# A change to a kernel

A Trainium2 kernel in Tile for eight cores. Each change is traced through the code before it is run; then its result is given, and at the end why.

## The inputs

From the reference program:

~~~python
D_MODEL = 1024
BATCH = 1
SEQ = 1024
DEPTH = 1
GRID_W = 64
Q_BLOCK = 128
ROPE_THETA = 10000.0
EPS = 1e-6
H_A = 8
QK_NOPE = 64
QK_ROPE = 32
V_DIM_A = 64
Q_LORA = 256
KV_LORA = 128
H_B = 8
KV_B = 2
HD_B = 64
D_FF = 4 * D_MODEL
PLE_DIM = 256
IN_SPLITS = [Q_LORA, KV_LORA + QK_ROPE, H_B * HD_B, KV_B * HD_B, KV_B * HD_B, D_MODEL, D_MODEL]
D_IN = sum(IN_SPLITS)
kernel_name = "hybrid_mla_axial_gqa_gated_block"
_drawn_inputs = setup_float32
def setup_float32(seed: int = 0) -> dict:
    key = jax.random.key(0)
    ks = jax.random.split(key, 24)
    f32 = jnp.float32
    def w(k, shape, fan_in):
        return jax.random.normal(k, shape, f32) * (fan_in ** -0.5)
    def gain(k, shape):
        return 1.0 + 0.05 * jax.random.normal(k, shape, f32)
    L = DEPTH
    return {
        "x": jax.random.normal(ks[0], (BATCH, SEQ, D_MODEL), f32),
        "p": jax.random.normal(ks[1], (DEPTH, BATCH, SEQ, PLE_DIM), f32),
        "g_mix": gain(ks[2], (L, D_MODEL)),
        "w_in": w(ks[3], (L, D_MODEL, D_IN), D_MODEL),
        "g_qa": gain(ks[4], (L, Q_LORA)),
        "w_qb": w(ks[5], (L, Q_LORA, H_A * (QK_NOPE + QK_ROPE)), Q_LORA),
        "g_kva": gain(ks[6], (L, KV_LORA)),
        "w_kvb": w(ks[7], (L, KV_LORA, H_A * (QK_NOPE + V_DIM_A)), KV_LORA),
        "g_qn": gain(ks[8], (L, HD_B)),
        "g_kn": gain(ks[9], (L, HD_B)),
        "w_oa": w(ks[10], (L, H_A * V_DIM_A, D_MODEL), H_A * V_DIM_A),
        "w_ob": w(ks[11], (L, H_B * HD_B, D_MODEL), H_B * HD_B),
        "w_o": w(ks[12], (L, D_MODEL, D_MODEL), D_MODEL),
        "g_mlp": gain(ks[13], (L, D_MODEL)),
        "w_up": w(ks[14], (L, D_MODEL, D_FF), D_MODEL),
        "w_down": w(ks[15], (L, D_FF, D_MODEL), D_FF),
        "g_ple": gain(ks[16], (L, D_MODEL)),
        "w_ple_gate": w(ks[17], (L, D_MODEL, D_MODEL), D_MODEL),
        "w_ple": w(ks[18], (L, PLE_DIM, D_MODEL), PLE_DIM),
        "g_final": gain(ks[19], (D_MODEL,)),
    }
def setup_float32(seed=0):
    import zlib
    import numpy as np
    out = dict(_drawn_inputs(seed))
    spreads = {}
    factors = {'g_mix': 8.0,
     'g_qa': 8.0,
     'g_kva': 8.0,
     'g_qn': 8.0,
     'g_kn': 8.0,
     'g_ple': 200.0,
     'g_mlp': 5.852,
     'p': 3.418,
     'w_ple_gate': 4.874,
     'w_ple': 3.408}
    for name, (base, spread) in spreads.items():
        noise = np.random.default_rng([zlib.crc32(name.encode()), seed]).standard_normal(out[name].shape)
        drawn = base * np.exp(spread * noise) if base else spread * noise
        out[name] = __import__('jax').numpy.asarray(drawn.astype(out[name].dtype))
    for name, factor in factors.items():
        out[name] = (out[name] * factor).astype(out[name].dtype)
    return out
def setup_inputs():
    return {k: jnp.asarray(v).astype(jnp.bfloat16) for k, v in setup_float32(0).items()}
~~~

## The kernel

This version passes the check below. Parts that the changes do not touch are left out, as marked.

~~~python
import numpy as np
import concourse.bass as bass
import concourse.tile as tile
from concourse import mybir
from concourse.libnrt import (
    PhysicalAddress,
    get_dma_mask_from_physical,
    logical_to_physical_core_id,
)
P = 128
S = 1024
D = 1024
NT = 8
F32 = mybir.dt.float32
F16 = mybir.dt.float16
BF16 = mybir.dt.bfloat16
ALU = mybir.AluOpType
ACTF = mybir.ActivationFunctionType
AX = mybir.AxisListType
EPS = 1e-6
SCALE_A = 96.0 ** -0.5
SCALE_B = 64.0 ** -0.5
GROUPS = [list(range(8))]
AXES = ("core_a", "core_b", "hbm")
def input_shard_spec():
    return {
        "x": (None, AXES, None),
        "p": (None, None, AXES, None),
        "w_up": (None, None, "hbm"),
        "w_down": (None, "hbm", None),
    }
# ... lines 32 to 35 left out
    def cs(pos):
        a = pos.astype(np.float32)[:, None] * inv[None, :]
        return np.cos(a), np.sin(a)
    c1, s1 = cs(t)
    cr, sr = cs(t // 64)
    cc, sc = cs(t % 64)
# ... lines 42 to 45 left out
def kernel(tc, ins, outs):
# ... lines 47 to 52 left out
    id16_d = nc.inline_tensor(np.eye(P, dtype=np.float16), name="id16")
    pid = nc.sync.partition_id()
    from contextlib import ExitStack
    with ExitStack() as es:
        E = mybir.EngineType
        es.enter_context(tc.manual_schedule(engines={E.PE, E.Activation, E.DVE, E.SP, E.Pool}))
        const = es.enter_context(tc.sbuf_pool(name="const", bufs=1))
        act = es.enter_context(tc.sbuf_pool(name="act", bufs=1))
        wk = es.enter_context(tc.sbuf_pool(name="wk", bufs=2))
        ring = es.enter_context(tc.sbuf_pool(name="ring", bufs=10))
        attn_es = es.enter_context(ExitStack())
        attn = attn_es.enter_context(tc.sbuf_pool(name="attn", bufs=1))
        ps = attn_es.enter_context(tc.psum_pool(name="ps", bufs=2))
        def big():
            return ps.tile([P, 1024], F32, name="big", tag="big")
        def mm(name="mm"):
            return ps.tile([P, 512], F32, name=name, tag="mm")
        def tp(dt=F16):
            return ps.tile([P, 1024], dt, name="tp", tag="tp", bufs=1)
        def ops():
            return ps.tile([P, 512], F32, name="o", tag="o", bufs=1)
        x_sb = act.tile([P, D], BF16, name="x_sb")
        nc.scalar.dma_start(out=x_sb[:], in_=x_in[:, :])
        def bcast(name, src, n, eng):
            t = const.tile([P, n], BF16, name=name)
            eng.dma_start(out=t[:], in_=src.partition_broadcast(P))
            return t
        g_mix = bcast("g_mix", ins["g_mix"][0], D, nc.scalar)
        id16 = const.tile([P, P], F16, name="id16s")
        nc.scalar.dma_start(out=id16[:], in_=id16_d[:, :])
        warm = const.tile([P, 512], BF16, name="warm")
        nc.vector.memset(warm[:], 0.0)
        warm2 = const.tile([P, 1], F32, name="warm2")
        nc.scalar.activation(warm2[:], warm[:, 0:1], ACTF.Exp)
        tab = const.tile([P, 192], F32, name="tab")
        nc.sync.dma_start(out=tab[:], in_=tab_d[bass.ds(pid * P, P), :])
        def w_cols(src, lo, n):
            t = ring.tile([P, 8, n], BF16, name="w", tag="w")
            nc.sync.dma_start(
                out=t[:], in_=src[:, lo : lo + n].rearrange("(k p) n -> p k n", p=P)
            )
            return t
        def w_rows(src, lo, nk):
            t = ring.tile([P, nk, D], BF16, name="w", tag="w")
            nc.sync.dma_start(
                out=t[:],
                in_=src[lo * P : (lo + nk) * P, :].rearrange("(k p) n -> p k n", p=P),
            )
            return t
        w_kv = ring.tile([P, 8, 416], BF16, name="w", tag="w")
        w_in_r = w_in.rearrange("(k p) n -> p k n", p=P)
        nc.sync.dma_start(out=w_kv[:, :, 0:160], in_=w_in_r[:, :, 256:416])
        nc.sync.dma_start(out=w_kv[:, :, 160:416], in_=w_in_r[:, :, 928:1184])
        g_kn = bcast("g_kn", ins["g_kn"][0], 64, nc.sync)
        g_kva = bcast("g_kva", ins["g_kva"][0], 128, nc.sync)
        w_kvb = const.tile([P, 1024], BF16, name="w_kvb")
        nc.sync.dma_start(out=w_kvb[:], in_=ins["w_kvb"][0])
        w_qB = w_cols(w_in, 416, 512)
        g_qn = bcast("g_qn", ins["g_qn"][0], 64, nc.sync)
        w_ql = w_cols(w_in, 0, 256)
        g_qa = bcast("g_qa", ins["g_qa"][0], 256, nc.sync)
        w_qb = const.tile([P, 2, 768], BF16, name="w_qb")
        nc.sync.dma_start(
            out=w_qb[:], in_=ins["w_qb"][0].rearrange("(k p) n -> p k n", p=P)
        )
        mhalf = const.tile([P, 8], F32, name="mhalf")
        nc.gpsimd.memset(mhalf[:], -0.5)
        kvt = attn.tile([P, 4, P], F16, name="kvt")
        nc.gpsimd.memset(kvt[:, 1, :], 0.0)
        nc.gpsimd.memset(kvt[:, 1, 0:1], 1.0)
        nc.gpsimd.memset(kvt[:, 1, 96:97], 1.0)
        nc.gpsimd.memset(kvt[:, 2:4, 64:128], 0.0)
        nc.gpsimd.memset(kvt[:, 2:4, 64:65], 1.0)
        payB = attn.tile([P, 386], F16, name="payB")
        nc.gpsimd.memset(payB[:, 320:321], 1.0)
        nc.gpsimd.memset(payB[:, 385:386], 1.0)
        payK = attn.tile([P, 8, P], F16, name="payK")
        payV = attn.tile([P, 8, 65], F16, name="payV")
        nc.gpsimd.memset(payV[:, :, 64:65], 1.0)
        idb = const.tile([P, P], BF16, name="idb")
        h2P = act.tile([P, 8, P], BF16, name="h2P")
        f_in = act.tile([P, D], BF16, name="f_in")
        qtA = attn.tile([P, 8, P], F16, name="qtA")
        nc.gpsimd.memset(qtA[:], 0.0)
        qtB = attn.tile([P, 8, P], F16, name="qtB")
# ... lines 138 to 142 left out
        def fold(g, sc, name):
            cg = const.tile([P, 64], F32, name=name + "c")
            sg = const.tile([P, 64], F32, name=name + "s")
# ... lines 146 to 157 left out
        def rsqrt(ss, n, k=1, name="r"):
            ms = wk.tile([P, k], F32, name="ms", tag="ms%d" % k)
            nc.vector.tensor_scalar(
                ms[:], ss, 1.0 / n, EPS, op0=ALU.mult, op1=ALU.add
            )
            r = act.tile([P, k], F32, name=name)
            nc.gpsimd.tensor_tensor(r[:], ms[:], mhalf[:, :k], ALU.pow)
            return r
        gat = act.tile([P, 2, 8, 512], BF16, name="gat")
        nc.vector.memset(gat[:], 0.0)
        ss0 = act.tile([P, 1], F32, name="ss0")
        h = attn.tile([P, D], F16, name="h")
        nc.scalar.activation(h[:], x_sb[:], ACTF.Square, accum_out=ss0[:])
        r0 = rsqrt(ss0[:], D, name="r0")
        nc.vector.scalar_tensor_tensor(
            h[:], x_sb[:], r0[:], g_mix[:], op0=ALU.mult, op1=ALU.mult
        )
        def transpose_halves(src, dst, dt, ident):
            for hh in range(2):
                pt = (
                    ps.tile([P, 512], dt, name="o", tag="o", bufs=1)
                    if hh else ps.tile([P, 512], dt, name="tp", tag="tp", bufs=1)
                )
                for k in range(4):
                    c = (4 * hh + k) * P
                    nc.tensor.transpose(pt[:, k * P : (k + 1) * P], src[:, c : c + P], ident[:])
                ptv = pt[:].rearrange("p (k t) -> p k t", k=4)
                if hh:
                    nc.scalar.copy(dst[:, 4:8, :], ptv)
                else:
                    nc.vector.tensor_copy(dst[:, 0:4, :], ptv)
        def keep_warm(n):
            wp = big()
            for _ in range(n):
                nc.tensor.matmul(wp[:, 0:512], warm[:, 0:P], warm[:], start=True, stop=True)
        keep_warm(13)
        hT = attn.tile([P, 8, P], F16, name="hT")
        transpose_halves(h, hT, F16, id16)
        cgk, sgk = fold(g_kn, 1.0, "fk")
        tabq = const.tile([P, 64], F32, name="tabq")
        nc.vector.tensor_scalar_mul(tabq[:], tab[:, 0:64], SCALE_A)
        def proj(dst, hTt, w, n, lo=0, kk=8, k0=0, start=True, stop=True):
            for k in range(kk):
                nc.tensor.matmul(
                    dst, hTt[:, k0 + k, :], w[:, k, lo : lo + n],
                    start=start and k == 0, stop=stop and k == kk - 1,
                )
        zx = mm("zx")
        zy = mm("zy")
        zq = ps.tile([P, 512], F32, name="o", tag="o", bufs=1)
        zqB = big()
        for k in range(8):
            nc.tensor.matmul(zx[:, 0:160], hT[:, k, :], w_kv[:, k, 128:288], start=k == 0, stop=k == 7)
# ... lines 211 to 217 left out
        sq = wk.tile([P, 512], BF16, name="sq", tag="sq")
        ssc = act.tile([P, 3], F32, name="ssc")
# ... lines 220 to 231 left out
        rc = act.tile([P, 3], F32, name="rc")
        nc.gpsimd.tensor_scalar_add(rc[:], ssc[:], EPS)
        nc.gpsimd.tensor_tensor(rc[:], rc[:], mhalf[:, 0:3], ALU.pow)
        w_kk = const.tile([P, 512], BF16, name="w_kk")
# ... lines 236 to 239 left out
        t1 = wk.tile([P, 128], F32, name="t1k", tag="t1k")
        t2 = wk.tile([P, 128], F32, name="t2k", tag="t2k")
        t3 = wk.tile([P, 32], F32, name="t3", tag="t3")
        t4 = wk.tile([P, 32], F32, name="t4", tag="t4")
# ... lines 244 to 257 left out
        for t in range(2):
            nc.vector.tensor_tensor(
                t4[:, 16 * t : 16 * t + 16], zpe[:, 16 - 16 * t : 32 - 16 * t],
                s1[:, 16 * t : 16 * t + 16], ALU.mult,
            )
        nc.vector.tensor_add(t1[:], t1[:], t2[:])
# ... lines 264 to 269 left out
        nc.vector.scalar_tensor_tensor(
            kvt[:, 0, :], zy[:, 0:128], rc[:, 0:1], g_kva[:], op0=ALU.mult, op1=ALU.mult
        )
        ptk = ps.tile([P, 512], F16, name="mm", tag="mm")
        for i in (1, 2, 3):
            nc.tensor.transpose(ptk[:, i * P : (i + 1) * P], kvt[:, i, :], id16[:])
        ptc = tp()
        nc.tensor.transpose(ptc[:, 0:P], kvt[:, 0, :], id16[:])
        nc.vector.tensor_copy(payB[:, 0:256], ptk[:, 256:512])
        ckT = attn.tile([P, P], F16, name="ckT")
        nc.vector.tensor_copy(ckT[:], ptc[:, 0:P])
        everyB = attn.tile([P, 8, 386], F16, name="everyB")
        kA = [attn.tile([P, 8, 4, P], F16, name="kA%d" % i) for i in range(2)]
        vA = attn.tile([P, 8, 8, 65], F16, name="vA")
        def after(d, inst):
            tc.add_manual_dep(
                d.ins, inst.ins.name,
                mybir.DependencyInfo(mybir.DependencyClass.Sync, mybir.DependencyReason.DATA),
                reason="exchange first",
            )
        cc = es.enter_context(tc.collective(
            replica_groups=GROUPS,
            shared_outs=[everyB[:], kA[0][:], vA[:], kA[1][:], h2P[:], f_in[:], gat[:]],
            sems=10,
        ))
        cc.remote_dma_broadcast_einops(
            everyB[:], payB[:], remote_sem=cc.sems[0], repeat="R p f -> S p R f"
        )
        proj(zqB[:, 0:512], hT, w_qB, 512)
        sq3 = wk.tile([P, 512], F32, name="sq3", tag="pr", bufs=3)
        pKv = payK[:].rearrange("p (e o) t -> p e o t", o=2)
        for o in range(2):
            lo = 64 - 64 * o
            nc.scalar.copy(
                pKv[lo : lo + 64, :, o, :],
                ptk[lo : lo + 64, P : 2 * P].unsqueeze(1).to_broadcast([64, 4, P]),
            )
        nc.scalar.activation(sq3[:], zqB[:, 0:512], ACTF.Square, scale=0.125)
        cgq, sgq = fold(g_qn, SCALE_B, "fq")
        ssB = act.tile([P, 8], F32, name="ssB")
        nc.vector.tensor_reduce(
            ssB[:], sq3[:].rearrange("p (h d) -> p h d", h=8), axis=AX.X, op=ALU.add
        )
        rB = act.tile([P, 8], F32, name="rB")
        nc.gpsimd.tensor_scalar_add(rB[:], ssB[:], EPS)
        nc.gpsimd.tensor_tensor(rB[:], rB[:], mhalf[:, 0:8], ALU.pow)
        b1 = wk.tile([P, 512], F32, name="b1", tag="pr", bufs=3)
        b2 = wk.tile([P, 512], F32, name="b2", tag="pr", bufs=3)
# ... lines 318 to 346 left out
        for i, (dst, src) in enumerate((
            (kA[0][:].rearrange("p r h t -> p r (h t)"), payK[:, 0:4, :].rearrange("p h t -> p (h t)")),
            (vA[:].rearrange("p r h t -> p r (h t)"), payV[:].rearrange("p h t -> p (h t)")),
            (kA[1][:].rearrange("p r h t -> p r (h t)"), payK[:, 4:8, :].rearrange("p h t -> p (h t)")),
        )):
# ... lines 352 to 356 left out
        ssq = act.tile([P, 1], F32, name="ssq")
        sq2 = wk.tile([P, 512], BF16, name="sq", tag="sq")
# ... lines 359 to 361 left out
        rq = act.tile([P, 1], F32, name="rq")
# ... lines 363 to 374 left out
        cq = attn.tile([P, 256], F16, name="cq")
# ... lines 376 to 378 left out
        qTB = attn.tile([P, 8, P], F16, name="qTB")
        nc.vector.tensor_copy(qTB[:], ptB[:].rearrange("p (k t) -> p k t", k=8))
        nc.gpsimd.tensor_copy(idb[:], id16[:])
        for sem, t in zip(cc.sems[0:4], (everyB, kA[0], vA, kA[1])):
            cc.wait_inc(sem, 16, acquire=[t[:]])
        w_g = []
        for j in range(4):
            t = ring.tile([P, 8, 512], BF16, name="w", tag="w")
# ... lines 387 to 393 left out
        p_sb = act.tile([P, 256], BF16, name="p_sb")
        nc.sync.dma_start(out=p_sb[:], in_=p_in[:, :])
        w_ple = const.tile([P, 2, D], BF16, name="w_ple")
# ... lines 397 to 403 left out
        g_ple = bcast("g_ple", ins["g_ple"][0], D, nc.sync)
        g_fin = bcast("g_fin", ins["g_final"][:], D, nc.sync)
        tq1 = wk.tile([P, 8, 32], F32, name="tq1", tag="tq1")
        tq2 = wk.tile([P, 8, 32], F32, name="tq2", tag="tq2")
        qTA = attn.tile([P, 8, P], F16, name="qTA")
        qa = []
        def latent_proj():
            ptq = tp()
            for k in range(2):
                nc.tensor.transpose(ptq[:, k * P : (k + 1) * P], cq[:, k * P : (k + 1) * P], id16[:])
            cqT = attn.tile([P, 2, P], F16, name="cqT")
            nc.scalar.copy(cqT[:], ptq[:, 0:256].rearrange("p (k t) -> p k t", k=2))
            for hh in range(2):
                t = mm("qa")
                proj(t[:, 0:384], cqT, w_qb, 384, lo=384 * hh, kk=2)
                qa.append(t)
        def latent_q(b):
            qav = qa[b][:, 0:384].rearrange("p (h d) -> p h d", h=4)
            qtv = qtA[:, 4 * b : 4 * b + 4, :].rearrange("p (e o) d -> p e o d", o=2)
            zr = qav[:, :, 64:96]
            nc.vector.tensor_tensor(
                tq1[:, 4 * b : 4 * b + 4, :], zr,
                tabq[:, 0:32].unsqueeze(1).to_broadcast([P, 4, 32]), ALU.mult,
            )
            for t in range(2):
                nc.vector.tensor_tensor(
                    tq2[:, 4 * b : 4 * b + 4, 16 * t : 16 * t + 16],
                    zr[:, :, 16 - 16 * t : 32 - 16 * t],
                    tabq[:, 32 + 16 * t : 48 + 16 * t].unsqueeze(1).to_broadcast([P, 4, 16]),
                    ALU.mult,
                )
            for o in range(2):
                src = qav.rearrange("p (e o) d -> p e o d", o=2)[:, :, o, 0:64]
                nc.scalar.activation(
                    qtv[:, :, o, 64 * o : 64 * o + 64], src, ACTF.Copy, scale=SCALE_A
                )
                nc.gpsimd.tensor_add(
                    qtv[:, :, o, 64 - 32 * o : 96 - 32 * o],
                    tq1[:, 4 * b : 4 * b + 4, :].rearrange("p (e o) d -> p e o d", o=2)[:, :, o, :],
                    tq2[:, 4 * b : 4 * b + 4, :].rearrange("p (e o) d -> p e o d", o=2)[:, :, o, :],
                )
        def latent_qT():
            pt = tp()
            for k in range(8):
                nc.tensor.transpose(pt[:, k * P : (k + 1) * P], qtA[:, k, :], id16[:])
            nc.scalar.copy(qTA[:], pt[:].rearrange("p (k t) -> p k t", k=8))
        tg = act.tile([P, 2048], F16, name="tg")
        def gate(j):
            zg = mm("zg")
            proj(zg[:], hT, w_g[j], 512)
            sl = slice(512 * j, 512 * j + 512)
            nc.scalar.activation(tg[:, sl], zg[:], ACTF.Tanh, scale=0.5)
            nc.gpsimd.tensor_scalar(tg[:, sl], tg[:, sl], 0.5, 0.5, op0=ALU.mult, op1=ALU.add)
        pw = act.tile([P, D], F32, name="pw")
        NH = 16
# ... lines 459 to 461 left out
        qT = [qTB[:, h_, :] for h_ in range(8)] + [qTA[:, h_, :] for h_ in range(8)]
        def keys(i, lo, n):
            if i < 8:
                c = P * (i // 4)
                return everyB[:, lo : lo + n, c : c + P] if n > 1 else everyB[:, lo, c : c + P]
            hd = i - 8
            t = kA[hd // 4]
            return t[:, lo : lo + n, hd % 4, :] if n > 1 else t[:, lo, hd % 4, :]
        def vals(i, k):
            if i < 8:
                c = 256 + 65 * (i // 4)
                return everyB[:, k, c : c + 65]
            return vA[:, k, i - 8, :]
        q2s, prs = {}, {}
        o_cur = [None]
        oT = act.tile([P, 8, P], F16, name="oT")
        def scores(i):
            s_ = big()
            for hh in range(2):
                nc.tensor.matmul(
                    s_[:, 512 * hh : 512 * hh + 512], qT[i], keys(i, 4 * hh, 4),
                    start=True, stop=True,
                )
            t, hd, col = qtok[i]
            nc.vector.tensor_reduce(
                t[:, hd, col : col + 1], s_[:], axis=AX.X, op=ALU.max, negate=True
            )
        def shifted_q(i):
            t, hd, col = qtok[i]
            pt = tp()
            nc.tensor.transpose(pt[:, 0:P], t[:, hd, :], id16[:])
            q2 = wk.tile([P, P], F16, name="q2", tag="q2", bufs=3)
            nc.vector.tensor_copy(q2[:], pt[:, 0:P])
            q2s[i] = q2
        def probs(i):
            q2 = q2s.pop(i)
            pr = wk.tile([P, 8, P], F16, name="pr", tag="pr", bufs=3)
            for half in range(2):
                st = mm("st")
                for k in range(4):
                    nc.tensor.matmul(
                        st[:, P * k : P * k + P], keys(i, 4 * half + k, 1), q2[:],
                        start=True, stop=True,
                    )
                nc.scalar.activation(
                    pr[:, 4 * half : 4 * half + 4, :],
                    st[:].rearrange("p (k t) -> p k t", k=4), ACTF.Exp,
                )
            prs[i] = pr
        def values(i):
            pr = prs.pop(i)
            if i % 4 == 0:
                o_cur[0] = ops()
            o_ps = o_cur[0]
            c = 65 * (i % 4)
            for k in range(8):
                nc.tensor.matmul(
                    o_ps[:, c : c + 65], pr[:, k, :], vals(i, k), start=k == 0, stop=k == 7
                )
            if i % 4 == 3:
                grp = i // 4
                ov = o_ps[:, 0:260].rearrange("p (h d) -> p h d", h=4)
                rl = act.tile([P, 4], F32, name="rl%d" % grp)
                nc.vector.reciprocal(rl[:].unsqueeze(2), ov[:, :, 64:65])
                o_sb = act.tile([P, 256], F16, name="o_sb%d" % grp)
                nc.vector.tensor_tensor(
                    o_sb[:].rearrange("p (h d) -> p h d", h=4), ov[:, :, 0:64],
                    rl[:].unsqueeze(2).to_broadcast([P, 4, 64]), ALU.mult,
                )
                done.append((grp, o_sb))
        def flush():
            while done:
                grp, o_sb = done.pop(0)
                pt = tp()
                for k in range(2):
                    nc.tensor.transpose(
                        pt[:, k * P : (k + 1) * P], o_sb[:, k * P : (k + 1) * P], id16[:]
                    )
                nc.scalar.copy(
                    oT[:, 2 * grp : 2 * grp + 2, :],
                    pt[:, 0:256].rearrange("p (k t) -> p k t", k=2),
                )
        done = []
        fill = {
            0: latent_proj, 1: lambda: (latent_q(0), latent_q(1)), 3: latent_qT,
            8: lambda: gate(0), 16: lambda: gate(1), 17: lambda: gate(2), 18: lambda: gate(3),
        }
        for i in range(NH + 3):
            if i < NH:
                scores(i)
            if 0 <= i - 1 < NH:
                shifted_q(i - 1)
            if 0 <= i - 2 < NH:
                probs(i - 2)
            if i == NH:
                flush()
            if 0 <= i - 3 < NH:
                values(i - 3)
            if i in fill:
                fill[i]()
        flush()
        attn_es.close()
        late = es.enter_context(tc.sbuf_pool(name="late", bufs=1, reuse_waits="tile"))
        psl = es.enter_context(tc.psum_pool(name="psl", bufs=6, reuse_waits="tile"))
        def bank(name="bank"):
            return psl.tile([P, 512], F32, name=name, tag="bank")
        def transpose_half(src, dst, hh, dt, ident):
            pt = psl.tile([P, 512], dt, name="tpl", tag="tpl", bufs=2)
            for k in range(4):
                c = (4 * hh + k) * P
                nc.tensor.transpose(pt[:, k * P : (k + 1) * P], src[:, c : c + P], ident[:])
            ptv = pt[:].rearrange("p (k t) -> p k t", k=4)
            if hh:
                nc.scalar.copy(dst[:, 4:8, :], ptv)
            else:
                nc.vector.tensor_copy(dst[:, 0:4, :], ptv)
        def embed():
            ptp = psl.tile([P, 512], BF16, name="tpl", tag="tpl", bufs=2)
            for k in range(2):
                nc.tensor.transpose(ptp[:, k * P : (k + 1) * P], p_sb[:, k * P : (k + 1) * P], idb[:])
            pT = act.tile([P, 2, P], BF16, name="pT")
            nc.scalar.copy(pT[:], ptp[:, 0:256].rearrange("p (k t) -> p k t", k=2))
            for hh in range(2):
                pp = bank("pp")
                proj(pp[:], pT, w_ple, 512, lo=512 * hh, kk=2)
                nc.scalar.activation(pw[:, 512 * hh : 512 * hh + 512], pp[:], ACTF.Copy, scale=0.5)
        m1 = late.tile([P, D], F16, name="m1")
        m2 = late.tile([P, D], F16, name="m2")
        mg = late.tile([P, D], F16, name="mg")
        mgT = late.tile([P, 8, P], F16, name="mgT")
        for hh in range(2):
            sl = slice(512 * hh, 512 * hh + 512)
            yb = bank("yb")
            proj(yb[:], oT, w_ob, 512, lo=512 * hh, kk=4)
            nc.vector.tensor_tensor(m2[:, sl], yb[:], tg[:, 1024 + 512 * hh : 1536 + 512 * hh], ALU.mult)
        for hh in range(2):
            sl = slice(512 * hh, 512 * hh + 512)
            ya = bank("ya")
            for k in range(4):
                nc.tensor.matmul(
                    ya[:], oT[:, 4 + k, :], w_oa[:, k, sl], start=k == 0, stop=k == 3
                )
            nc.vector.tensor_tensor(m1[:, sl], ya[:], tg[:, sl], ALU.mult)
            nc.vector.tensor_tensor(mg[:, sl], m1[:, sl], m2[:, sl], ALU.add)
        transpose_half(mg, mgT, 0, F16, id16)
        transpose_half(mg, mgT, 1, F16, id16)
        def residual(acc, base, scale, g, name, post=1.0):
            x1 = late.tile([P, D], F32, name="x_" + name, tag="x_" + name)
            ssn = act.tile([P, 2], F32, name="ss_" + name)
            hn = late.tile([P, D], BF16, name="h_" + name)
            hnT = late.tile([P, 8, P], BF16, name="hT_" + name)
            def square(hh):
                sl = slice(512 * hh, 512 * hh + 512)
                jk = wk.tile([P, 512], BF16, name="sq", tag="sq")
                nc.scalar.activation(
                    jk[:], x1[:, sl], ACTF.Square, scale=1.0 / 32, accum_out=ssn[:, hh : hh + 1]
                )
            for hh in range(2):
                sl = slice(512 * hh, 512 * hh + 512)
                if scale is None:
                    nc.vector.tensor_tensor(x1[:, sl], acc[hh][:], base[:, sl], ALU.add)
                else:
                    nc.vector.scalar_tensor_tensor(
                        x1[:, sl], acc[hh][:], scale, base[:, sl], op0=ALU.mult, op1=ALU.add
                    )
                nc.vector.scalar_tensor_tensor(
                    hn[:, sl], x1[:, sl], post, g[:, sl], op0=ALU.mult, op1=ALU.mult
                )
                if hh == 0:
                    transpose_half(hn, hnT, 0, BF16, idb)
                    square(0)
            ms = act.tile([P, 1], F32, name="ms_" + name)
            def finish():
                transpose_half(hn, hnT, 1, BF16, idb)
                square(1)
                nc.gpsimd.tensor_tensor(ms[:], ssn[:, 0:1], ssn[:, 1:2], ALU.add)
                nc.gpsimd.tensor_scalar_add(ms[:], ms[:], EPS)
            return x1, hnT, ms, finish
        xo = [bank("xo") for _ in range(2)]
        for j in range(2):
            for hh in range(2):
                proj(
                    xo[hh][:], mgT, w_o[j], 512, lo=512 * hh,
                    kk=4, k0=4 * j, start=j == 0, stop=j == 1,
                )
        embed()
        x1, h2T, ms1, finish_h2T = residual(xo, x_sb, None, g_mlp, "1")
        def to_sibling(dst, src, sem):
            for arm in tc.SwitchCoreId([E.Pool], n=128):
                there = logical_to_physical_core_id(arm.logical ^ 1)
                pa = PhysicalAddress.from_phys(there)
                cc.remote_dma(
                    dst[:], src[:], remote_sem=sem, pid=pa.pnc, routing_id=pa.rid,
                    dma_engine_mask=get_dma_mask_from_physical(arm.pa.phys, there),
                )
            cc.wait_inc(sem, 16, acquire=[dst[:]])
        w_u = [w_cols(ins["w_up"][0], 512 * c, 512) for c in range(4)]
        r2 = act.tile([P, 1], F32, name="r2")
        uT = [late.tile([P, 16, P], BF16, name="uT%d" % i) for i in range(2)]
        def up_part(up, c, hT_, ks):
            for f in range(4):
                for k in ks:
                    nc.tensor.matmul(
                        up[:, f * P : (f + 1) * P], w_u[c][:, k, f * P : (f + 1) * P],
                        hT_[:, k, :], start=k == 0, stop=k == 7,
                    )
        def up_out(up, c, dst):
            rl = wk.tile([P, 512], F32, name="rl", tag="pr", bufs=3)
            nc.scalar.activation(rl[:], up[:], ACTF.Relu)
            nc.vector.tensor_tensor(
                dst[:, 4 * c : 4 * c + 4, :], rl[:].rearrange("p (f t) -> p f t", f=4),
                rl[:].rearrange("p (f t) -> p f t", f=4), ALU.mult,
            )
        up4 = [bank("up") for _ in range(4)]
        for f in range(4):
            for k in range(4):
                nc.tensor.matmul(
                    up4[f][:, 0:P], w_u[0][:, k, f * P : (f + 1) * P], h2T[:, k, :],
                    start=k == 0, stop=False,
                )
        finish_h2T()
        to_sibling(h2P, h2T, cc.sems[4])
        w_d = []
        for c in range(4):
            t = ring.tile([P, 4, D], BF16, name="w", tag="w")
            d = nc.sync.dma_start(
                out=t[:],
                in_=ins["w_down"][0][512 * c : 512 * c + 512, :].rearrange("(k p) n -> p k n", p=P),
            )
            w_d.append(t)
            if c == 0:
                w_d0 = d
        wpg = [w_cols(ins["w_ple_gate"][0], 512 * hh, 512) for hh in range(2)]
        for f in range(4):
# ... lines 696 to 700 left out
            rl = wk.tile([P, 512], F32, name="rl", tag="pr", bufs=3)
# ... lines 702 to 710 left out
        for c in range(4):
            up = bank("up")
            up_part(up, c, h2P, range(8))
            up_out(up, c, uT[1])
        def down_proj(src):
            f_ = [bank("f") for _ in range(2)]
            for hh in range(2):
                for c in range(4):
                    proj(
                        f_[hh][:], src, w_d[c], 512, lo=512 * hh,
                        kk=4, k0=4 * c, start=c == 0, stop=c == 3,
                    )
            return f_
        fp = down_proj(uT[1])
        part = late.tile([P, D], BF16, name="part")
        nc.vector.tensor_copy(part[:, 0:512], fp[0][:])
        nc.scalar.copy(part[:, 512:1024], fp[1][:])
        to_sibling(f_in, part, cc.sems[5])
        f_ps = down_proj(uT[0])
        for hh in range(2):
            sl = slice(512 * hh, 512 * hh + 512)
            nc.vector.scalar_tensor_tensor(
                x1[:, sl], f_in[:, sl], r2[:], x1[:, sl], op0=ALU.mult, op1=ALU.add
            )
        x2, h3T, ms2, finish_h3T = residual(f_ps, x1, r2[:], g_ple, "2", post=0.5)
        chunks = ((0, 512), (512, 256), (768, 256))
        x2p = late.tile([P, D], F32, name="x2p")
        nc.gpsimd.tensor_tensor(x2p[:, 0:512], x2[:, 0:512], pw[:, 0:512], ALU.add)
        zp = [bank("zp") for _ in chunks]
        def gate_part(i, ks):
            lo, n = chunks[i]
            for k in ks:
                nc.tensor.matmul(
                    zp[i][:, 0:n], h3T[:, k, :],
                    wpg[lo // 512][:, k, lo % 512 : lo % 512 + n], start=k == 0, stop=k == 7,
                )
        for i in range(3):
            gate_part(i, range(4))
        finish_h3T()
        r3h = act.tile([P, 1], F32, name="r3h")
        nc.gpsimd.tensor_tensor(r3h[:], ms2[:], mhalf[:, 0:1], ALU.pow)
        nc.gpsimd.tensor_tensor(x2p[:, 512:1024], x2[:, 512:1024], pw[:, 512:1024], ALU.add)
        x3 = late.tile([P, D], F32, name="x3", tag="x_1")
        x3g = late.tile([P, D], F32, name="x3g")
        ss3 = act.tile([P, 3], F32, name="ss3")
        for i, (lo, n) in enumerate(chunks):
            gate_part(i, range(4, 8))
            sl = slice(lo, lo + n)
            th = wk.tile([P, 512], F32, name="th", tag="pr", bufs=3)
            nc.scalar.activation(th[:, 0:n], zp[i][:, 0:n], ACTF.Tanh, scale=r3h[:])
            nc.vector.tensor_tensor(th[:, 0:n], th[:, 0:n], pw[:, sl], ALU.mult)
            nc.vector.tensor_tensor(x3[:, sl], th[:, 0:n], x2p[:, sl], ALU.add)
            jk = wk.tile([P, 512], BF16, name="sq", tag="sq")
            nc.scalar.activation(
                jk[:, 0:n], x3[:, sl], ACTF.Square, scale=1.0 / 32, accum_out=ss3[:, i : i + 1]
            )
            if i == 0:
                nc.gpsimd.tensor_tensor(x3g[:, sl], x3[:, sl], g_fin[:, sl], ALU.mult)
        nc.vector.tensor_tensor(x3g[:, 512:1024], x3[:, 512:1024], g_fin[:, 512:1024], ALU.mult)
        r3 = act.tile([P, 1], F32, name="r3")
        nc.vector.scalar_tensor_tensor(
            r3[:], ss3[:, 0:1], EPS, ss3[:, 1:2], op0=ALU.add, op1=ALU.add
        )
        nc.vector.tensor_add(r3[:], r3[:], ss3[:, 2:3])
        nc.gpsimd.tensor_tensor(r3[:], r3[:], mhalf[:, 0:1], ALU.pow)
        fin = late.tile([P, D], BF16, name="fin")
        nc.vector.tensor_scalar_mul(fin[:, 0:512], x3g[:, 0:512], r3[:])
        nc.scalar.activation(fin[:, 512:768], x3g[:, 512:768], ACTF.Copy, scale=r3[:])
        nc.vector.tensor_scalar_mul(fin[:, 768:1024], x3g[:, 768:1024], r3[:])
        total = [0, 0]
        for arm in tc.SwitchCoreId([E.Pool], n=128):
            me = arm.logical % 8
            here = arm.pa
            there = logical_to_physical_core_id(arm.logical - me)
            pa = PhysicalAddress.from_phys(there)
            counts = [
                bin(get_dma_mask_from_physical(
                    logical_to_physical_core_id(arm.logical - me + r), there
                )).count("1")
                for r in range(8)
            ]
            sums = [sum(counts[0:4]), sum(counts[4:8])]
            assert total in ([0, 0], sums)
            total = sums
            for hh in range(2):
                sl = slice(512 * hh, 512 * hh + 512)
                cc.remote_dma(
                    gat[:, hh, me, :], fin[:, sl], remote_sem=cc.sems[6 + 2 * hh + me // 4],
                    pid=pa.pnc, routing_id=pa.rid,
                    dma_engine_mask=get_dma_mask_from_physical(here.phys, there),
                )
            if me:
                for hh in range(2):
                    for g in range(2):
                        for _ in range(total[g] // 16):
                            cc.remote_sem_update(
                                cc.sems[6 + 2 * hh + g], pid=here.pnc, routing_id=here.rid,
                                dma_engine_mask=get_dma_mask_from_physical(here.phys, here.phys),
                            )
        ov = out[0].rearrange("(r p) (h f) -> p h r f", r=8, h=2)
        for hh in range(2):
            for g in range(2):
                cc.wait_inc(
                    cc.sems[6 + 2 * hh + g], total[g], acquire=[gat[:, hh, 4 * g : 4 * g + 4, :]]
                )
                nc.sync.dma_start(
                    out=ov[:, hh, 4 * g : 4 * g + 4, :], in_=gat[:, hh, 4 * g : 4 * g + 4, :]
                )
~~~

## The check

Each version is built for the chip and then run in the instruction-level simulator with its race detector on. The run must end, and the outputs must be finite and agree with the reference within bounds. A version can fail by a data race, a semaphore race, a deadlock, NaN or inf, wrong values, a read of memory that it has not written, or a refusal by the build. The simulator fills memory that was never written with NaN and refuses most reads of bytes that still belong to an earlier tile. Tile gives a tile its slot at its first write; tiles of one tag take their slots in the order in which the code first writes them, while other ready work may be reordered; a deadlock over slots is found when the kernel is built.

## Change 1, to the kernel above

~~~diff
--- before.py
+++ after.py
@@ -111,10 +111,6 @@
         g_qn = bcast("g_qn", ins["g_qn"][0], 64, nc.sync)
         w_ql = w_cols(w_in, 0, 256)
         g_qa = bcast("g_qa", ins["g_qa"][0], 256, nc.sync)
-        w_qb = const.tile([P, 2, 768], BF16, name="w_qb")
-        nc.sync.dma_start(
-            out=w_qb[:], in_=ins["w_qb"][0].rearrange("(k p) n -> p k n", p=P)
-        )
         mhalf = const.tile([P, 8], F32, name="mhalf")
         nc.gpsimd.memset(mhalf[:], -0.5)
         kvt = attn.tile([P, 4, P], F16, name="kvt")
@@ -186,8 +182,8 @@
                     nc.scalar.copy(dst[:, 4:8, :], ptv)
                 else:
                     nc.vector.tensor_copy(dst[:, 0:4, :], ptv)
-        def keep_warm(n):
-            wp = big()
+        def keep_warm(n, other=False):
+            wp = ps.tile([P, 512], F32, name="o", tag="o", bufs=1) if other else big()
             for _ in range(n):
                 nc.tensor.matmul(wp[:, 0:512], warm[:, 0:P], warm[:], start=True, stop=True)
         keep_warm(13)
@@ -275,18 +271,12 @@
             nc.tensor.transpose(ptk[:, i * P : (i + 1) * P], kvt[:, i, :], id16[:])
         ptc = tp()
         nc.tensor.transpose(ptc[:, 0:P], kvt[:, 0, :], id16[:])
-        nc.vector.tensor_copy(payB[:, 0:256], ptk[:, 256:512])
+        pay_done = nc.vector.tensor_copy(payB[:, 0:256], ptk[:, 256:512])
         ckT = attn.tile([P, P], F16, name="ckT")
         nc.vector.tensor_copy(ckT[:], ptc[:, 0:P])
         everyB = attn.tile([P, 8, 386], F16, name="everyB")
         kA = [attn.tile([P, 8, 4, P], F16, name="kA%d" % i) for i in range(2)]
         vA = attn.tile([P, 8, 8, 65], F16, name="vA")
-        def after(d, inst):
-            tc.add_manual_dep(
-                d.ins, inst.ins.name,
-                mybir.DependencyInfo(mybir.DependencyClass.Sync, mybir.DependencyReason.DATA),
-                reason="exchange first",
-            )
         cc = es.enter_context(tc.collective(
             replica_groups=GROUPS,
             shared_outs=[everyB[:], kA[0][:], vA[:], kA[1][:], h2P[:], f_in[:], gat[:]],
@@ -295,6 +285,16 @@
         cc.remote_dma_broadcast_einops(
             everyB[:], payB[:], remote_sem=cc.sems[0], repeat="R p f -> S p R f"
         )
+        def after(d, inst):
+            tc.add_manual_dep(
+                d.ins, inst.ins.name,
+                mybir.DependencyInfo(mybir.DependencyClass.Sync, mybir.DependencyReason.DATA),
+                reason="exchange first",
+            )
+        w_qb = const.tile([P, 2, 768], BF16, name="w_qb")
+        after(nc.sync.dma_start(
+            out=w_qb[:], in_=ins["w_qb"][0].rearrange("(k p) n -> p k n", p=P)
+        ), pay_done)
         proj(zqB[:, 0:512], hT, w_qB, 512)
         sq3 = wk.tile([P, 512], F32, name="sq3", tag="pr", bufs=3)
         pKv = payK[:].rearrange("p (e o) t -> p e o t", o=2)
@@ -530,21 +530,24 @@
                 )
                 done.append((grp, o_sb))
         def flush():
-            while done:
-                grp, o_sb = done.pop(0)
-                pt = tp()
+            pt = tp()
+            lo = 2 * done[0][0]
+            n = 2 * len(done)
+            for m, (grp, o_sb) in enumerate(done):
                 for k in range(2):
-                    nc.tensor.transpose(
-                        pt[:, k * P : (k + 1) * P], o_sb[:, k * P : (k + 1) * P], id16[:]
-                    )
-                nc.scalar.copy(
-                    oT[:, 2 * grp : 2 * grp + 2, :],
-                    pt[:, 0:256].rearrange("p (k t) -> p k t", k=2),
-                )
+                    c = (2 * m + k) * P
+                    nc.tensor.transpose(pt[:, c : c + P], o_sb[:, k * P : (k + 1) * P], id16[:])
+            nc.vector.tensor_copy(
+                oT[:, lo : lo + n, :], pt[:, 0 : n * P].rearrange("p (k t) -> p k t", k=n)
+            )
+            done.clear()
         done = []
         fill = {
-            0: latent_proj, 1: lambda: (latent_q(0), latent_q(1)), 3: latent_qT,
-            8: lambda: gate(0), 16: lambda: gate(1), 17: lambda: gate(2), 18: lambda: gate(3),
+            0: lambda: keep_warm(3, True),
+            1: lambda: (latent_proj(), keep_warm(3, True), latent_q(0), latent_q(1)),
+            4: latent_qT,
+            8: lambda: gate(0), 15: lambda: gate(1),
+            16: lambda: (flush(), gate(2)), 17: lambda: gate(3),
         }
         for i in range(NH + 3):
             if i < NH:
@@ -553,8 +556,6 @@
                 shifted_q(i - 1)
             if 0 <= i - 2 < NH:
                 probs(i - 2)
-            if i == NH:
-                flush()
             if 0 <= i - 3 < NH:
                 values(i - 3)
             if i in fill:
@@ -572,19 +573,18 @@
                 nc.tensor.transpose(pt[:, k * P : (k + 1) * P], src[:, c : c + P], ident[:])
             ptv = pt[:].rearrange("p (k t) -> p k t", k=4)
             if hh:
-                nc.scalar.copy(dst[:, 4:8, :], ptv)
+                nc.vector.tensor_copy(dst[:, 4:8, :], ptv)
             else:
-                nc.vector.tensor_copy(dst[:, 0:4, :], ptv)
-        def embed():
-            ptp = psl.tile([P, 512], BF16, name="tpl", tag="tpl", bufs=2)
-            for k in range(2):
-                nc.tensor.transpose(ptp[:, k * P : (k + 1) * P], p_sb[:, k * P : (k + 1) * P], idb[:])
-            pT = act.tile([P, 2, P], BF16, name="pT")
-            nc.scalar.copy(pT[:], ptp[:, 0:256].rearrange("p (k t) -> p k t", k=2))
-            for hh in range(2):
-                pp = bank("pp")
-                proj(pp[:], pT, w_ple, 512, lo=512 * hh, kk=2)
-                nc.scalar.activation(pw[:, 512 * hh : 512 * hh + 512], pp[:], ACTF.Copy, scale=0.5)
+                nc.scalar.copy(dst[:, 0:4, :], ptv)
+        ptp = psl.tile([P, 512], BF16, name="tpl", tag="tpl", bufs=2)
+        for k in range(2):
+            nc.tensor.transpose(ptp[:, k * P : (k + 1) * P], p_sb[:, k * P : (k + 1) * P], idb[:])
+        pT = act.tile([P, 2, P], BF16, name="pT")
+        nc.scalar.copy(pT[:], ptp[:, 0:256].rearrange("p (k t) -> p k t", k=2))
+        def embed(hh):
+            pp = bank("pp")
+            proj(pp[:], pT, w_ple, 512, lo=512 * hh, kk=2)
+            nc.scalar.activation(pw[:, 512 * hh : 512 * hh + 512], pp[:], ACTF.Copy, scale=0.5)
         m1 = late.tile([P, D], F16, name="m1")
         m2 = late.tile([P, D], F16, name="m2")
         mg = late.tile([P, D], F16, name="mg")
@@ -631,9 +631,9 @@
                     transpose_half(hn, hnT, 0, BF16, idb)
                     square(0)
             ms = act.tile([P, 1], F32, name="ms_" + name)
+            square(1)
             def finish():
                 transpose_half(hn, hnT, 1, BF16, idb)
-                square(1)
                 nc.gpsimd.tensor_tensor(ms[:], ssn[:, 0:1], ssn[:, 1:2], ALU.add)
                 nc.gpsimd.tensor_scalar_add(ms[:], ms[:], EPS)
             return x1, hnT, ms, finish
@@ -644,7 +644,7 @@
                     xo[hh][:], mgT, w_o[j], 512, lo=512 * hh,
                     kk=4, k0=4 * j, start=j == 0, stop=j == 1,
                 )
-        embed()
+        embed(0)
         x1, h2T, ms1, finish_h2T = residual(xo, x_sb, None, g_mlp, "1")
         def to_sibling(dst, src, sem):
             for arm in tc.SwitchCoreId([E.Pool], n=128):
@@ -672,6 +672,7 @@
                 dst[:, 4 * c : 4 * c + 4, :], rl[:].rearrange("p (f t) -> p f t", f=4),
                 rl[:].rearrange("p (f t) -> p f t", f=4), ALU.mult,
             )
+        embed(1)
         up4 = [bank("up") for _ in range(4)]
         for f in range(4):
             for k in range(4):
@@ -726,63 +727,11 @@
         nc.vector.tensor_copy(part[:, 0:512], fp[0][:])
         nc.scalar.copy(part[:, 512:1024], fp[1][:])
         to_sibling(f_in, part, cc.sems[5])
-        f_ps = down_proj(uT[0])
-        for hh in range(2):
-            sl = slice(512 * hh, 512 * hh + 512)
-            nc.vector.scalar_tensor_tensor(
-                x1[:, sl], f_in[:, sl], r2[:], x1[:, sl], op0=ALU.mult, op1=ALU.add
-            )
-        x2, h3T, ms2, finish_h3T = residual(f_ps, x1, r2[:], g_ple, "2", post=0.5)
-        chunks = ((0, 512), (512, 256), (768, 256))
-        x2p = late.tile([P, D], F32, name="x2p")
-        nc.gpsimd.tensor_tensor(x2p[:, 0:512], x2[:, 0:512], pw[:, 0:512], ALU.add)
-        zp = [bank("zp") for _ in chunks]
-        def gate_part(i, ks):
-            lo, n = chunks[i]
-            for k in ks:
-                nc.tensor.matmul(
-                    zp[i][:, 0:n], h3T[:, k, :],
-                    wpg[lo // 512][:, k, lo % 512 : lo % 512 + n], start=k == 0, stop=k == 7,
-                )
-        for i in range(3):
-            gate_part(i, range(4))
-        finish_h3T()
-        r3h = act.tile([P, 1], F32, name="r3h")
-        nc.gpsimd.tensor_tensor(r3h[:], ms2[:], mhalf[:, 0:1], ALU.pow)
-        nc.gpsimd.tensor_tensor(x2p[:, 512:1024], x2[:, 512:1024], pw[:, 512:1024], ALU.add)
-        x3 = late.tile([P, D], F32, name="x3", tag="x_1")
-        x3g = late.tile([P, D], F32, name="x3g")
-        ss3 = act.tile([P, 3], F32, name="ss3")
-        for i, (lo, n) in enumerate(chunks):
-            gate_part(i, range(4, 8))
-            sl = slice(lo, lo + n)
-            th = wk.tile([P, 512], F32, name="th", tag="pr", bufs=3)
-            nc.scalar.activation(th[:, 0:n], zp[i][:, 0:n], ACTF.Tanh, scale=r3h[:])
-            nc.vector.tensor_tensor(th[:, 0:n], th[:, 0:n], pw[:, sl], ALU.mult)
-            nc.vector.tensor_tensor(x3[:, sl], th[:, 0:n], x2p[:, sl], ALU.add)
-            jk = wk.tile([P, 512], BF16, name="sq", tag="sq")
-            nc.scalar.activation(
-                jk[:, 0:n], x3[:, sl], ACTF.Square, scale=1.0 / 32, accum_out=ss3[:, i : i + 1]
-            )
-            if i == 0:
-                nc.gpsimd.tensor_tensor(x3g[:, sl], x3[:, sl], g_fin[:, sl], ALU.mult)
-        nc.vector.tensor_tensor(x3g[:, 512:1024], x3[:, 512:1024], g_fin[:, 512:1024], ALU.mult)
-        r3 = act.tile([P, 1], F32, name="r3")
-        nc.vector.scalar_tensor_tensor(
-            r3[:], ss3[:, 0:1], EPS, ss3[:, 1:2], op0=ALU.add, op1=ALU.add
-        )
-        nc.vector.tensor_add(r3[:], r3[:], ss3[:, 2:3])
-        nc.gpsimd.tensor_tensor(r3[:], r3[:], mhalf[:, 0:1], ALU.pow)
-        fin = late.tile([P, D], BF16, name="fin")
-        nc.vector.tensor_scalar_mul(fin[:, 0:512], x3g[:, 0:512], r3[:])
-        nc.scalar.activation(fin[:, 512:768], x3g[:, 512:768], ACTF.Copy, scale=r3[:])
-        nc.vector.tensor_scalar_mul(fin[:, 768:1024], x3g[:, 768:1024], r3[:])
         total = [0, 0]
         for arm in tc.SwitchCoreId([E.Pool], n=128):
             me = arm.logical % 8
             here = arm.pa
             there = logical_to_physical_core_id(arm.logical - me)
-            pa = PhysicalAddress.from_phys(there)
             counts = [
                 bin(get_dma_mask_from_physical(
                     logical_to_physical_core_id(arm.logical - me + r), there
@@ -792,21 +741,78 @@
             sums = [sum(counts[0:4]), sum(counts[4:8])]
             assert total in ([0, 0], sums)
             total = sums
+            for n_sem in range(4 if me else 0):
+                for _ in range(total[n_sem % 2] // 16):
+                    cc.remote_sem_update(
+                        cc.sems[6 + n_sem], pid=here.pnc, routing_id=here.rid,
+                        dma_engine_mask=get_dma_mask_from_physical(here.phys, here.phys),
+                    )
+        f_ps = down_proj(uT[0])
+        for hh in range(2):
+            sl = slice(512 * hh, 512 * hh + 512)
+            nc.vector.scalar_tensor_tensor(
+                x1[:, sl], f_in[:, sl], r2[:], x1[:, sl], op0=ALU.mult, op1=ALU.add
+            )
+        x2, h3T, ms2, finish_h3T = residual(f_ps, x1, r2[:], g_ple, "2", post=0.5)
+        chunks = ((0, 512), (512, 256), (768, 256))
+        zp = [bank("zp") for _ in chunks]
+        def gate_part(i, ks):
+            lo, n = chunks[i]
+            for k in ks:
+                nc.tensor.matmul(
+                    zp[i][:, 0:n], h3T[:, k, :],
+                    wpg[lo // 512][:, k, lo % 512 : lo % 512 + n], start=k == 0, stop=k == 7,
+                )
+        for i in range(3):
+            gate_part(i, range(4))
+        finish_h3T()
+        r3h = act.tile([P, 1], F32, name="r3h")
+        nc.gpsimd.tensor_tensor(r3h[:], ms2[:], mhalf[:, 0:1], ALU.pow)
+        x3 = late.tile([P, D], F32, name="x3", tag="x_1")
+        x3g = late.tile([P, D], F32, name="x3g")
+        ss3 = act.tile([P, 3], F32, name="ss3")
+        ths = []
+        for i, (lo, n) in enumerate(chunks):
+            gate_part(i, range(4, 8))
+            th = wk.tile([P, 512], F32, name="th", tag="pr", bufs=3)
+            nc.scalar.activation(th[:, 0:n], zp[i][:, 0:n], ACTF.Tanh, scale=r3h[:])
+            ths.append(th)
+        for i, (lo, n) in enumerate(chunks):
+            sl = slice(lo, lo + n)
+            th = ths[i]
+            nc.vector.scalar_tensor_tensor(
+                th[:, 0:n], th[:, 0:n], 1.0, pw[:, sl], op0=ALU.add, op1=ALU.mult
+            )
+            eng = nc.gpsimd if i == 0 else nc.vector
+            eng.tensor_tensor(x3[:, sl], th[:, 0:n], x2[:, sl], ALU.add)
+            jk = wk.tile([P, 512], BF16, name="sq", tag="sq")
+            nc.scalar.activation(
+                jk[:, 0:n], x3[:, sl], ACTF.Square, scale=1.0 / 32, accum_out=ss3[:, i : i + 1]
+            )
+            if i == 0:
+                nc.gpsimd.tensor_tensor(x3g[:, sl], x3[:, sl], g_fin[:, sl], ALU.mult)
+        nc.vector.tensor_tensor(x3g[:, 512:1024], x3[:, 512:1024], g_fin[:, 512:1024], ALU.mult)
+        r3 = act.tile([P, 1], F32, name="r3")
+        nc.vector.scalar_tensor_tensor(
+            r3[:], ss3[:, 0:1], EPS, ss3[:, 1:2], op0=ALU.add, op1=ALU.add
+        )
+        nc.vector.tensor_add(r3[:], r3[:], ss3[:, 2:3])
+        nc.gpsimd.tensor_tensor(r3[:], r3[:], mhalf[:, 0:1], ALU.pow)
+        fin = late.tile([P, D], BF16, name="fin")
+        nc.vector.tensor_scalar_mul(fin[:, 0:512], x3g[:, 0:512], r3[:])
+        nc.scalar.activation(fin[:, 512:768], x3g[:, 512:768], ACTF.Copy, scale=r3[:])
+        nc.vector.tensor_scalar_mul(fin[:, 768:1024], x3g[:, 768:1024], r3[:])
+        for arm in tc.SwitchCoreId([E.Pool], n=128):
+            me = arm.logical % 8
+            there = logical_to_physical_core_id(arm.logical - me)
+            pa = PhysicalAddress.from_phys(there)
             for hh in range(2):
                 sl = slice(512 * hh, 512 * hh + 512)
                 cc.remote_dma(
                     gat[:, hh, me, :], fin[:, sl], remote_sem=cc.sems[6 + 2 * hh + me // 4],
                     pid=pa.pnc, routing_id=pa.rid,
-                    dma_engine_mask=get_dma_mask_from_physical(here.phys, there),
-                )
-            if me:
-                for hh in range(2):
-                    for g in range(2):
-                        for _ in range(total[g] // 16):
-                            cc.remote_sem_update(
-                                cc.sems[6 + 2 * hh + g], pid=here.pnc, routing_id=here.rid,
-                                dma_engine_mask=get_dma_mask_from_physical(here.phys, here.phys),
-                            )
+                    dma_engine_mask=get_dma_mask_from_physical(arm.pa.phys, there),
+                )
         ov = out[0].rearrange("(r p) (h f) -> p h r f", r=8, h=2)
         for hh in range(2):
             for g in range(2):
~~~

### Trace

1. Hunks in order.
 a. The `w_qb` tile and load move from before `mhalf` to after the everyB broadcast, with a Sync dependency on `pay_done`.
 b. `keep_warm(n, other)` may write a `[P,512]` F32 tile of tag "o" (bufs=1).
 c. `pay_done` names the copy into `payB[:, 0:256]`; `after` moves below `cc`.
 d. `flush` uses one `tp()` for all of `done`, one vector copy into `oT`, then `done.clear()`.
 e. `fill`: latent_proj moves from 0 to 1, latent_qT from 3 to 4, gates to 8, 15, 16, 17; flush runs at 16 and after the loop.
 f. `transpose_half` swaps its copy engines; `embed` is split, with the `ptp`/`pT` part ahead of the mixer; `square(1)` leaves `finish`.
 g. The remote_sem_update block moves before `down_proj(uT[0])`; `x2p` goes; the tail becomes two loops; the final sends get their own switch.

2. `w_qb`: readers are `proj(t[:, 0:384], cqT, w_qb, 384, ...)` in latent_proj, far later. The name is bound before that. Is `after` used between its old and new places? Between them stand only `cc = ...` and the broadcast, both printed. The SP queue waits at this load until `pay_done`. Does `pay_done` need something queued on SP behind it? Behind ptk and kvt it needs w_kv, g_kn, g_kva and `tab`, all issued earlier on SP. No cycle forms.

3. PSUM: big 2x4 KiB = 4 banks, mm 2, tp 1 (1024 F16 = 2 KiB), o 1: 8 banks. `tp()` in flush holds [P,1024] F16, 8 blocks of 128. At fill 16, which groups are done? At trip i, values(i-3) has run: at i=16 values(13) has run, so groups 0, 1, 2 (values 3, 7, 11). n=6, columns 0..767, lo=0. After the loop, i=18 ran values(15): group 3, lo=6, n=2. `oT` 0..5 and 6..7 are covered.

4. The dtypes in flush: the transpose output is F16 from F16 `o_sb`, and `nc.vector.tensor_copy` reads PSUM and writes SBUF F16. Legal. `done` is non-empty at both calls, so `done[0][0]` exists.

5. keep_warm "o" at i=0 and i=1. Earlier "o" holders: transpose_halves, then `zq`. Readers of zq sit in left-out lines 357-378, before the loop in code. First ops() is at values(0), i=3. keep_warm's tile has no reader, so it frees after its matmuls. Order in code: zq, warm, warm, o. Each matmul writes one bank with N=512, BF16 operands, `warm` memset. `o` is then written with start=k==0 per 65-column slice, fully closed before the next group begins, so the bank-wide bit clear harms nothing.

6. Loop order. i=0: scores(0), keep_warm. i=1: scores(1), shifted_q(0), then latent_proj: `ptq = tp()` after shifted_q's pt; two mm tiles "qa" both held until latent_q(0), latent_q(1). Between them keep_warm uses "o", not "mm". Do other mm tiles get written while qa is held? latent_q(0) and (1) follow in the same trip; probs(0) at i=2 takes `mm("st")` afterwards. Each qa tile is read by DVE (tq1, tq2) and ACT (activation Copy), whose queued predecessors do not need later mm slots. No cycle.

7. latent_qT at i=4 after values(1). Who reads qTA? scores(8) at i=8 takes `qT[8]`; i=4 precedes it. But qtok is in left-out lines 459-461; for i>=8 it presumably refers to qtA with the max column, written by scores(8). qTA is read from qtA at i=4, before that write. qtA was written at trip 1 by latent_q, so written before read.

8. Gates: gate(1) at i=15 takes mm after probs(13), gate(2) at 16 after flush, gate(3) at 17 after probs(15). Each zg is read by Tanh on ACT. `w_g[j]` is a ring tile loaded before the loop. tg columns 0..2047 are covered by four gates. hT is in attn, closed after the loop. At fill 15, gate(1) needs the ring unchanged. At 17: probs(15) ran at i=17. Fine.

9. `attn_es.close()` follows. The pool `late` uses reuse_waits="tile". embed's `ptp` is now the first psl tile written: tag "tpl", bufs 2 = 2 banks, and bank 6: 8 in all. It reads p_sb and idb, both written earlier. `pT` comes from act, unchanged in size.
 "tpl" order: ptp, mg half 0, mg half 1, hn... Each is read by its copy at once. `embed(hh)` reads pT, a closure variable now in kernel scope.

10. "bank" order: yb, yb, ya, ya, xo, xo, pp(0), then pp(1), up4 x4, [lines 696-710], up x4, f, f, f, f, zp x3. Slots 6: yb0, yb1, ya0, ya1, xo0, xo1 fill 0..5; pp0 takes one freed by yb0; pp1 one freed; up4 four. xo0 and xo1 are read in residual (DVE) before up4. Live at most: pp1 plus four up4 plus one. Copies: pp1 is read by ACT behind residual's copies. Does ACT's queue ahead of that block? It holds pp0's Copy, the hn half-0 scalar.copy, square(0), square(1); all need DVE writes of x1, which need xo. No dependence on PE work behind embed(1). Good.

11. `square(1)` now precedes the half-1 transpose: it reads x1[:, 512:1024], written in the hh=1 trip before it. `jk` uses tag "sq" bufs 2. ssn[:,1:2] is written before ms in finish. In the "2" case scale=r2. In residual "1", x1 is later changed by `x1 = f_in*r2 + x1`, after square.

12. transpose_half on DVE for half 1 and ACT for half 0: same destination slices, PSUM BF16 or F16 read; legal on both.

13. The early remote_sem_update block: before, increments came after the sends on Pool, and the waits at the end. Now cores with me != 0 increment their own sems 6..9 by total//16 updates each, early. Index check: old `6 + 2*hh + g`; new n_sem 0..3 with `total[n_sem % 2]`: n_sem = 2*hh+g, so the same. Does anything clear or wait on 6..9 before the end? cc.wait_inc uses 0-3, 4, 5 earlier. On me=0 the increments come from the remote sends only; on others from self updates only, since sends go to `there`, the group's first core. So no semaphore mixes sources it did not mix earlier.
 Each update apparently adds 16: total//16 updates meet total.

14. Does the wait still have what it needs on me != 0? The final output read `gat` is of their own zeros, memset by DVE. The acquire on early increments on these cores orders nothing, but nothing remote writes there either. On me=0 the sems climb through the data DMAs. `total` is set in the first switch and read at the wait. `here` is per arm; the second switch uses `arm.pa.phys`. Equal values.

15. Is the new switch on Pool between to_sibling(f_in) and the rest a hazard? Its place follows `cc.wait_inc(sems[5])`, whichever engine carries that. Remote DMA `part` was issued earlier. Nothing in the block needs a later instruction. A core leaving the arms early is harmless: all arms end.

16. Tail algebra. Old: x2p = x2 + pw, x3 = tanh*pw + x2p = x2 + pw*(1+tanh). New: (th + 1.0)*pw, then + x2. Identical. pw = 0.5*embedding, so the sigmoid form holds.

17. Tag "pr", bufs=3: three `th` tiles are held across the first loop. Earlier "pr" holders are sq3, b1, b2, the `pr` tiles of probs and the `rl` tiles; all have readers before. Tanh i=0,1,2 takes the three slots; no fourth "pr" tile is written afterwards. No deadlock. `th` F32 in place on DVE, out equals in0 exactly aligned.

18. `eng = nc.gpsimd if i == 0`: operands x3, th, x2 in SBUF, legal for Pool. x3 shares tag "x_1" with x1 (late bufs=1). x1's last reader is residual "2" (`base[:, sl]`); x3's first write comes after. x2 is "x_2", separate. Is x2 alive? late, bufs 1, tag unique. Yes. ACT order: Tanh x3 then Square x3; Square needs DVE/Pool results, which need only Tanh outputs. The gate_part matmuls feed no later item in reverse.

19. zp: three banks started by gate_part(i, range(4)), continued by range(4,8), each its own bank, so no first-matmul clear crosses. zp slots: f_ps read by residual's DVE. Live f_ps 2 + zp 3 = 5 of 6.

20. Space: x2p (4 KiB) leaves late; nothing new of size. `const` keeps w_qb's 3 KiB.

21. Remaining doubt: `tc.add_manual_dep(d.ins, inst.ins.name, ...)` with a vector producer. The omitted lines 387-393 use `after` on a DMA in the same form with an unseen `inst`; `nc.vector.tensor_copy` returns an instruction like the DMA. The Trainium skill does not say more. The dependency is drawn in program order from an earlier instruction.

22. Weighing. The riskiest new access is the early self-increment of sems 6 to 9 ahead of the data sends: closed by `for n_sem in range(4 if me else 0)`, which keeps core 0's counts purely from the sends, and by no earlier wait on those sems. The second is the three held `th` tiles, closed by `bufs=3`. No fault was met on any printed line; a pass is forecast, with left-out lines 459-461 and 696-710 as the residual risk.

Verdict before the run: it passes the check (chance of passing: 80 in 100).

### Result

The version passed the check.

## Why change 1 passed

A near version deadlocked:

~~~text
concourse.bass_interp.DeadlockException: Deadlock detected!
Tile st_450 (needed by I-451, InstMatmult from kernel.py::502) is waiting for a slot of tag 'mm' of pool 'ps' (bufs=2); all of that tag's slots are held by qa_431, qa_434.
Tile w_1093 (needed by I-1094, InstDMACopy from kernel.py::91) is waiting for a slot of tag 'w' (without tag= or offset=, a tile's tag is its name) of pool 'ring' (bufs=10); all of that tag's slots are held by w_1089, w_1091, w_378, w_380, w_382, w_384, w_390, w_392, w_394, w_396.
If the tiles on a line above must be live at the same time, raise bufs= for their tag or give some of them another tag.
[cut]
~~~

From that version to this one:

~~~diff
--- before.py
+++ after.py
@@ -281,5 +281,5 @@
             replica_groups=GROUPS,
             shared_outs=[everyB[:], kA[0][:], vA[:], kA[1][:], h2P[:], f_in[:], gat[:]],
-            sems=11,
+            sems=10,
         ))
         cc.remote_dma_broadcast_einops(
@@ -545,6 +545,5 @@
         fill = {
             0: lambda: keep_warm(3, True),
-            1: lambda: (latent_proj(), keep_warm(3, True)),
-            2: lambda: (latent_q(0), latent_q(1)),
+            1: lambda: (latent_proj(), keep_warm(3, True), latent_q(0), latent_q(1)),
             4: latent_qT,
             8: lambda: gate(0), 15: lambda: gate(1),
@@ -743,8 +742,8 @@
             assert total in ([0, 0], sums)
             total = sums
-            for n_sem in range(4):
+            for n_sem in range(4 if me else 0):
                 for _ in range(total[n_sem % 2] // 16):
                     cc.remote_sem_update(
-                        cc.sems[6 + n_sem if me else 10], pid=here.pnc, routing_id=here.rid,
+                        cc.sems[6 + n_sem], pid=here.pnc, routing_id=here.rid,
                         dma_engine_mask=get_dma_mask_from_physical(here.phys, here.phys),
                     )
~~~

The place that could most easily have broken is the "mm" tag of pool `ps`, with bufs=2. `latent_proj` writes two "qa" tiles through `mm("qa")`, which fills both slots. They free only after `latent_q(0)` and `latent_q(1)` have read them. The loop runs `probs(i - 2)` before `fill[i]()`, so at i=2 `probs(0)` asks for `mm("st")` ahead of fill 2.

The near version put `2: lambda: (latent_q(0), latent_q(1))` there. `probs(0)` needed a slot whose release stood behind it in code order. The message states this: st_450 waits for tag 'mm', all slots held by qa_431, qa_434. The line naming w_1093 and the ten ring tiles is likely a consequence of the stalled loop, since later readers of those tiles never ran.

This version keeps all three calls in one entry, `1: lambda: (latent_proj(), keep_warm(3, True), latent_q(0), latent_q(1))`, so both tiles are read before trip 2. The `keep_warm` between them takes tag "o", not "mm". That tiles of one tag take slots in the order of first write is stated under The check; the message adds which tiles held the slots.

The other differing lines, sems 11 to 10, `range(4 if me else 0)` and `cc.sems[6 + n_sem]`, are not tied to this message.

The trace in hindsight. Step 6 decided it: both qa tiles are read in trip 1, and `probs(0)` takes its mm tile in trip 2.

Step 10's "Slots 6: yb0, yb1, ya0, ya1, xo0, xo1 fill 0..5" holds by count, and so does "Live at most: pp1 plus four up4 plus one". The one is the second xo tile: in code order pp0's Copy on ACT precedes the half-0 `nc.scalar.copy` into `h2T`, which the first up4 matmul reads. The maximum equals the six slots, so it is the order of reads that keeps the tag free of a cycle. Its "all need DVE writes of x1" is false for pp0's Copy, which needs only the matmuls of `embed(0)`; the conclusion stands.

Step 15's "whichever engine carries that" has a false premise: by default `cc.wait_inc` executes nothing and holds no engine, and this core's later reads and writes of `f_in` wait for the count, so the updates on Pool are not held by it.

Step 13's "apparently adds 16" was a guess, and step 5 (the readers of `zq`), step 7 (`qtok`), step 10 (the `up4` readers) and step 21 rested on left-out lines. The pass settles these for the simulator only; the chip was not run.

To carry over. When work is moved between trips of a software-pipelined loop whose order `tc.manual_schedule` fixes, check per tag that the readers of every held tile stand in code before the next first write that needs its slot.
